# A change to a kernel

A Trainium2 kernel in Tile for eight cores. Each change is traced through the code before it is run; then its result is given, and at the end why.

## The inputs

From the reference program:

~~~python
D_MODEL = 2048
BATCH = 1
SEQ = 256
DEPTH = 2
PLE_DIM = 256
D_A = D_MODEL // 2
A_GROUPS = 8
CONV_A_WIDTH = 31
D_B = D_MODEL // 2
RG_HEADS = 8
RG_HEAD_DIM = D_B // RG_HEADS
CONV_B_WIDTH = 4
RG_C = 8.0
SB_HEADS = 16
SB_HEAD_DIM = D_MODEL // SB_HEADS
BLOCK_Q = 128
D_FF = 4 * D_MODEL
N_EVEN = (DEPTH + 1) // 2
N_ODD = DEPTH // 2
EPS = 1e-6
D_IN_REC = 2 * D_A + 2 * D_B
kernel_name = "hybrid_conformer_rglru_stickbreaking_trunk"
_drawn_inputs = setup_float32
def setup_float32(seed: int = 0) -> dict:
    key = jax.random.key(0)
    ks = jax.random.split(key, 32)
    f32 = jnp.float32
    nrm = lambda k, shape, fan_in: jax.random.normal(k, shape, f32) * (fan_in ** -0.5)
    gain = lambda k, shape: 1.0 + 0.05 * jax.random.normal(k, shape, f32)
    small = lambda k, shape: 0.02 * jax.random.normal(k, shape, f32)
    a_c = jax.random.uniform(ks[16], (N_EVEN, D_B), f32, 0.9, 0.999)
    a0 = a_c ** (1.0 / RG_C)
    rg_lambda = jnp.log(a0) - jnp.log1p(-a0)
    return {
        "x": jax.random.normal(ks[0], (BATCH, SEQ, D_MODEL), f32),
        "p": jax.random.normal(ks[1], (DEPTH, BATCH, SEQ, PLE_DIM), f32),
        "norm_mix_g": gain(ks[2], (DEPTH, D_MODEL)),
        "norm_mlp_g": gain(ks[3], (DEPTH, D_MODEL)),
        "norm_ple_g": gain(ks[4], (DEPTH, D_MODEL)),
        "norm_f_g": gain(ks[5], (D_MODEL,)),
        "w_in_rec": nrm(ks[6], (N_EVEN, D_MODEL, D_IN_REC), D_MODEL),
        "conv_a_w": nrm(ks[7], (N_EVEN, CONV_A_WIDTH, D_A), CONV_A_WIDTH),
        "conv_a_b": small(ks[8], (N_EVEN, D_A)),
        "ln_a_g": gain(ks[9], (N_EVEN, D_A)),
        "ln_a_b": small(ks[10], (N_EVEN, D_A)),
        "conv_b_w": nrm(ks[11], (N_EVEN, CONV_B_WIDTH, D_B), CONV_B_WIDTH),
        "conv_b_b": small(ks[12], (N_EVEN, D_B)),
        "w_rg_a": nrm(ks[13], (N_EVEN, RG_HEADS, RG_HEAD_DIM, RG_HEAD_DIM), RG_HEAD_DIM),
        "b_rg_a": small(ks[14], (N_EVEN, D_B)),
        "w_rg_x": nrm(ks[15], (N_EVEN, RG_HEADS, RG_HEAD_DIM, RG_HEAD_DIM), RG_HEAD_DIM),
        "b_rg_x": small(ks[17], (N_EVEN, D_B)),
        "rg_lambda": rg_lambda,
        "w_out_rec": nrm(ks[18], (N_EVEN, D_A + D_B, D_MODEL), D_A + D_B),
        "w_qkv": nrm(ks[19], (N_ODD, D_MODEL, 3 * D_MODEL), D_MODEL),
        "w_o_attn": nrm(ks[20], (N_ODD, D_MODEL, D_MODEL), D_MODEL),
        "w_mlp_up": nrm(ks[21], (DEPTH, D_MODEL, D_FF), D_MODEL),
        "w_mlp_down": nrm(ks[22], (DEPTH, D_FF, D_MODEL), D_FF),
        "w_ple_proj": nrm(ks[23], (DEPTH, PLE_DIM, D_MODEL), PLE_DIM),
        "w_ple_gate": nrm(ks[24], (DEPTH, D_MODEL, D_MODEL), D_MODEL),
    }
def setup_float32(seed=0):
    import zlib
    import numpy as np
    out = dict(_drawn_inputs(seed))
    spreads = {}
    factors = {'norm_ple_g': 7.326, 'conv_a_b': 3.157, 'ln_a_b': 6.832, 'b_rg_a': 52.824, 'b_rg_x': 29.04}
    for name, (base, spread) in spreads.items():
        noise = np.random.default_rng([zlib.crc32(name.encode()), seed]).standard_normal(out[name].shape)
        drawn = base * np.exp(spread * noise) if base else spread * noise
        out[name] = __import__('jax').numpy.asarray(drawn.astype(out[name].dtype))
    for name, factor in factors.items():
        out[name] = (out[name] * factor).astype(out[name].dtype)
    return out
def setup_inputs():
    return {k: jnp.asarray(v).astype(jnp.bfloat16) for k, v in setup_float32(0).items()}
~~~

## The kernel

This version passes the check below.

~~~python
from concourse import mybir
import concourse.bass as bass
from concourse import masks
ACT = mybir.ActivationFunctionType
ALU = mybir.AluOpType
AX = mybir.AxisListType
BF = mybir.dt.bfloat16
F32 = mybir.dt.float32
C8 = ("core_a", "core_b", "hbm")
G8 = [list(range(8))]
EPS = 1e-6
def input_shard_spec():
    return {
        "x": (None, None, "core_a"),
        "norm_mix_g": (None, "core_a"),
        "w_in_rec": (None, "core_a", ("core_b", "hbm")),
        "norm_mlp_g": (None, C8),
        "norm_ple_g": (None, C8),
        "norm_f_g": (C8,),
        "conv_a_w": (None, None, C8),
        "conv_a_b": (None, C8),
        "ln_a_g": (None, C8),
        "ln_a_b": (None, C8),
        "conv_b_w": (None, None, C8),
        "conv_b_b": (None, C8),
        "w_rg_a": (None, C8, None, None),
        "b_rg_a": (None, C8),
        "w_rg_x": (None, C8, None, None),
        "b_rg_x": (None, C8),
        "rg_lambda": (None, C8),
        "w_out_rec": (None, None, C8),
        "w_o_attn": (None, None, C8),
        "w_mlp_up": (None, None, C8),
        "w_ple_proj": (None, None, C8),
        "w_ple_gate": (None, None, C8),
    }
class K:
    def __init__(self, tc, ins, outs, pools, cc):
        self.tc, self.nc, self.ins, self.outs = tc, tc.nc, ins, outs
        self.p, self.pmm, self.ptp, self.psm, self.pacc = pools
        self.cc = cc
        self.wq = []
        self.gate = None
        self.stream = []
        self.semi = 0
    def t(self, shape, dt, name, tag=None):
        return self.p.tile(shape, dt, name=name, tag=tag or name)
    def ps(self, name, dt=F32, pool=None):
        pool = pool or self.pmm
        n = 512 if dt == F32 else 1024
        return pool.tile([128, n], dt, name=name, tag=pool.name)
    def mm(self, out, lhsT, rhs, first=True, last=True):
        return self.nc.tensor.matmul(out, lhsT=lhsT, rhs=rhs, start=first, stop=last)
    def after(self, d, prev):
        self.tc.add_manual_dep(
            d.ins, prev.ins.name,
            mybir.DependencyInfo(mybir.DependencyClass.Sync, mybir.DependencyReason.DATA),
            reason="weight stream order")
    def wload(self, out, in_, inflight=4):
        d = self.nc.sync.dma_start(out=out, in_=in_)
        if self.gate is not None:
            self.after(d, self.gate)
        if len(self.wq) >= inflight:
            self.after(d, self.wq[-inflight])
        self.wq.append(d)
        return d
    def add(self, name, tag, shape, src, store, pieces=4):
        st = {}
        kk = shape[1] // pieces
        for i in range(pieces):
            def go(i=i):
                if i == 0:
                    st["w"] = self.t(shape, BF, name, tag=tag) if tag is None or isinstance(tag, str) else tag
                    store.append(st["w"])
                a, b = i * kk, (i + 1) * kk
                self.wload(st["w"][:, a:b], src(a, b) if callable(src) else src[:, a:b])
            self.stream.append(go)
    def extra(self, fn):
        self.stream.append(fn)
    def pump(self, n):
        for _ in range(min(n, len(self.stream))):
            self.stream.pop(0)()
    def wload2(self, out, in_, n=4):
        kk = out.shape[1] // n
        for i in range(n):
            self.wload(out[:, i * kk:(i + 1) * kk], in_[:, i * kk:(i + 1) * kk])
    def sem(self):
        s = self.cc.sems[self.semi]
        self.semi += 1
        return s
    def gather(self, dst, src):
        s = self.sem()
        inc = self.cc.remote_dma_broadcast_einops(dst, src, remote_sem=s, repeat="R p f -> S p R f")
        self.cc.wait_inc(s, inc, acquire=[dst])
    def a2a(self, dst, src):
        s = self.sem()
        inc = self.cc.remote_dma_broadcast_einops(dst, src, remote_sem=s, rearrange="R p S f -> S p R f")
        self.cc.wait_inc(s, inc, acquire=[dst])
def kernel(tc, ins, outs):
    nc = tc.nc
    with (
        tc.sbuf_pool(name="sb", bufs=1) as p,
        tc.tile_pool(name="mm", bufs=4, space=bass.MemoryType.PSUM) as pmm,
        tc.tile_pool(name="tp", bufs=1, space=bass.MemoryType.PSUM) as ptp,
        tc.tile_pool(name="sm", bufs=1, space=bass.MemoryType.PSUM) as psm,
        tc.tile_pool(name="acc", bufs=2, space=bass.MemoryType.PSUM) as pacc,
    ):
        def mk(shape, dt, name):
            return p.tile(shape, dt, name=name, tag=name)
        XA = [mk([128, 8, 256], BF, f"xa{h}") for h in range(2)]
        XB = [mk([128, 8, 256], BF, f"xb{h}") for h in range(2)]
        RS = [mk([128, 8, 256], BF, f"rs{h}") for h in range(2)]
        BW = mk([128, 16, 256], BF, "bw")
        WQ = [mk([128, 16, 256], BF, f"wq{i}") for i in range(2)]
        P0 = mk([128, 8, 256], BF, "p0")
        XST = mk([128, 8, 2], F32, "xst")
        LNS = [mk([128, 8, 2], F32, f"lns{h}") for h in range(2)]
        ST = {(n, h): mk([128, 8, 1], F32, f"st{n}{h}") for n in ("h1", "h2", "h3", "h4", "h5", "h6") for h in range(2)}
        shared = [t[:] for t in XA + XB + RS + LNS + WQ + [BW, P0, XST]] + [t[:] for t in ST.values()]
        with tc.collective(replica_groups=G8, shared_outs=shared, sems=44) as cc:
            with tc.manual_schedule():
                body(K(tc, ins, outs, (p, pmm, ptp, psm, pacc), cc), XA, XB, RS, LNS, ST, BW, WQ, P0, XST)
def body(k, XA, XB, RS, LNS, ST, BW, WQ, P0, XST):
    nc, tc, ins = k.nc, k.tc, k.ins
    V, A, P, T = nc.vector, nc.scalar, nc.gpsimd, nc.tensor
    H2 = range(2)
    x = ins["x"]
    xn = k.t([128, 2, 1024], BF, "xn", tag="wqkv2")
    lam = k.t([128, 1], BF, "lam")
    prow0 = k.t([8, 128], BF, "prow0")
    prowA = k.t([35, 128], BF, "prowA")
    k.wload(xn[:, 0, :], x[0, 0:128, :])
    A.dma_start(out=lam[:], in_=ins["rg_lambda"].rearrange("o n -> n o"))
    A.dma_start(out=prow0[:], in_=ins["norm_mix_g"][0, :].rearrange("(r n) -> r n", n=128))
    A.dma_start(out=prowA[0:31, :], in_=ins["conv_a_w"][0])
    k.wload(xn[:, 1, :], x[0, 128:256, :])
    A.dma_start(out=prowA[31:35, :], in_=ins["conv_b_w"][0])
    identb = k.t([128, 128], BF, "identb")
    identf = k.t([128, 128], F32, "identf")
    onesb = k.t([128, 1], BF, "onesb")
    onesc = k.t([128, 1], F32, "onesc")
    onesm = k.t([128, 256], F32, "onesm")
    lneps = k.t([128, 2], F32, "lneps")
    mlow = k.t([128, 128], F32, "mlow")
    mupp = k.t([128, 128], F32, "mupp")
    masks.make_identity(nc, identb[:])
    wcount = [0]
    def warmup(n):
        wcount[0] += 1
        warm = k.ps(f"warm{wcount[0]}", F32, k.psm)
        for _ in range(n):
            k.mm(warm[:, 0:128], identb[:], identb[:])
    warmup(10)
    V.tensor_copy(identf[:], identb[:])
    V.memset(onesb[:], 1.0)
    V.memset(onesc[:], 1.0)
    V.memset(onesm[:], 1.0)
    V.memset(lneps[:, 0:1], 0.0)
    V.memset(lneps[:, 1:2], EPS / 8)
    neghalf = k.t([128, 1], F32, "neghalf")
    negone = k.t([128, 1], F32, "negone")
    V.memset(neghalf[:], -0.5)
    V.memset(negone[:], -1.0)
    yaP = k.t([128, 30 + 256], BF, "yaP")
    xrP = k.t([128, 4 + 256], BF, "xrP")
    V.memset(yaP[:, 0:30], 0.0)
    V.memset(xrP[:, 0:4], 0.0)
    winv = ins["w_in_rec"][0].rearrange("(k q) n -> q k n", q=128)
    win = [WQ[i][:].rearrange("p a b -> p (a b)").rearrange("p (k n) -> p k n", k=4) for i in H2]
    for kk in range(8):
        k.wload(win[kk // 4][:, kk % 4, :], winv[:, kk, :])
    pid = nc.sync.partition_id()
    own = (pid % 4) * 256
    prowB = k.t([6, 128], BF, "prowB")
    prowG = k.t([10, 128], BF, "prowG")
    xo = k.t([128, 2, 256], BF, "xo")
    pn = k.t([128, 2, 2, 256], BF, "pn", tag="jk")
    wpj = [k.t([128, 2, 256], BF, f"wpj{l}") for l in range(2)]
    wrg = k.t([128, 2, 128], BF, "wrg")
    gfb = k.t([128, 256], BF, "gfb")
    for i, nme in enumerate(["conv_a_b", "ln_a_g", "ln_a_b", "conv_b_b", "b_rg_a", "b_rg_x"]):
        P.dma_start(out=prowB[i:i + 1, :], in_=ins[nme][:, :])
    nc.sync.dma_start(out=prowG[8:10, :], in_=ins["norm_mix_g"][1, bass.ds(own, 256)].rearrange("(c n) -> c n", n=128))
    nc.sync.dma_start(out=wrg[:, 0, :], in_= ins["w_rg_a"][0, 0])
    nc.sync.dma_start(out=wrg[:, 1, :], in_= ins["w_rg_x"][0, 0])
    def wcol(src, name, store, tag=None):
        k.add(name, tag, [128, 16, 256], src.rearrange("(k q) n -> q k n", q=128), store)
    def wup(l, store):
        for j in range(4):
            k.add(f"up{l}_{j}", f"up{j}", [128, 16, 256], ins["w_mlp_up"][l].rearrange("(k q) n -> q k n", q=128)[:, :, j * 256:(j + 1) * 256], store)
    def wdown0(store):
        v = ins["w_mlp_down"][0].rearrange("(k q) n -> q k n", q=128)
        for j in range(4):
            k.add(f"dn0_{j}", f"dn{j}", [128, 8, 512], lambda a, b, j=j: v[:, bass.ds(pid * 8 + a, b - a), j * 512:(j + 1) * 512], store)
    def wdown1(store):
        v = ins["w_mlp_down"][1].rearrange("(R u q) n -> q R u n", R=8, q=128)
        for j in range(4):
            k.add(f"dn1_{j}", f"dn{j}", [128, 16, 256], lambda a, b, j=j: v[:, a % 8:a % 8 + b - a, 2 * j + a // 8, bass.ds(pid * 256, 256)], store)
    wout, up, dn, wg, wqkv, wo = [], ([], []), ([], []), [], [], []
    wcol(ins["w_out_rec"][0], "wout", wout, tag=BW)
    k.extra(lambda: nc.sync.dma_start(out=xo[:], in_=x[0, :, bass.ds(own, 256)].rearrange("(h t) n -> t h n", t=128)))
    wup(0, up[0])
    wdown0(dn[0])
    wcol(ins["w_ple_gate"][0], "wg0", wg)
    for l in range(2):
        k.extra(lambda l=l: k.wload(pn[:, l], ins["p"][l, 0].rearrange("(h t) n -> t h n", t=128)))
        k.extra(lambda l=l: k.wload(wpj[l][:], ins["w_ple_proj"][l].rearrange("(k q) n -> q k n", q=128)))
    qkvv = ins["w_qkv"][0].rearrange("(k q) (g n) -> q k g n", q=128, g=3)
    for g in range(3):
        k.add(f"wqkv{g}", WQ[g] if g < 2 else None, [128, 16, 256], qkvv[:, :, g, bass.ds(pid * 256, 256)], wqkv)
    wcol(ins["w_o_attn"][0], "wo", wo)
    wup(1, up[1])
    wdown1(dn[1])
    wcol(ins["w_ple_gate"][1], "wg1", wg, tag=BW)
    c8 = k.t([128, 2], F32, "c8")
    xs = k.t([128, 4], F32, "xs")
    xsp = k.t([128, 2], F32, "xsp")
    rx = k.t([128, 2], F32, "rx")
    junk = P0[:].rearrange("p r n -> p (r n)")
    junk2 = k.t([128, 512], BF, "junk2", tag="part1")
    A.activation(c8[:, 0:1], lam[:], ACT.Softplus, scale=-1.0)
    def xsq(h):
        A.activation(junk[:, 0:512], xn[:, h, 0:512], ACT.Square, scale=8192 ** -0.5, accum_out=xs[:, 2 * h:2 * h + 1])
    def xstat(h):
        V.scalar_tensor_tensor(junk2[:], xn[:, h, 512:1024], 1.0 / 8192, xn[:, h, 512:1024], op0=ALU.mult, op1=ALU.mult, accum_out=xs[:, 2 * h + 1:2 * h + 2])
    xsq(0)
    for h in H2:
        xstat(h)
    groups = [(V, 0, 4), (A, 4, 4)]
    pxt = [k.ps(f"pxt{b}", BF, k.pacc) for b in H2]
    def xtrans(h):
        for b, (_, k0, n) in enumerate(groups):
            for i in range(n):
                kk = k0 + i
                T.transpose(pxt[b][:, i * 256 + h * 128:i * 256 + h * 128 + 128], xn[:, h, kk * 128:(kk + 1) * 128], identb[:])
    g0 = k.t([128, 8], F32, "g0")
    parAb = k.t([128, 35], BF, "parAb")
    pt = k.ps("pt0", BF, k.ptp)
    xtrans(0)
    T.transpose(pt[:, 0:8], prow0[:], identb[0:8, 0:8])
    xtrans(1)
    pt2 = k.ps("pt2", BF, k.psm)
    T.transpose(pt2[:, 0:35], prowA[:], identb[0:35, 0:35])
    V.tensor_copy(g0[:], pt[:, 0:8])
    dga = k.t([128, 31, 128], BF, "dga", tag="wo")
    dgb = k.t([128, 4, 128], BF, "dgb")
    dgt = k.t([128, 2], BF, "dgt")
    def diags(dst, a, n):
        P.affine_select(out=dst, in_=parAb[:, a:a + n].unsqueeze(2).to_broadcast([128, n, 128]), compare_op=ALU.is_equal, fill=0.0, base=0, pattern=[[0, n], [-1, 128]], channel_multiplier=1)
    xT = k.t([128, 8, 256], BF, "xT", tag="wg0")
    for i in range(4):
        for b, (e, k0, n) in enumerate(groups):
            kk = k0 + i
            src = pxt[b][:, i * 256:(i + 1) * 256]
            if e is V:
                V.tensor_scalar(xT[:, kk, :], src, g0[:, kk:kk + 1], None, op0=ALU.mult)
            else:
                A.activation(xT[:, kk, :], src, ACT.Copy, scale=g0[:, kk:kk + 1])
    xsq(1)
    V.tensor_copy(parAb[:], pt2[:, 0:35])
    for h in H2:
        V.scalar_tensor_tensor(xsp[:, h:h + 1], xs[:, 2 * h:2 * h + 1], EPS / 8, xs[:, 2 * h + 1:2 * h + 2], op0=ALU.add, op1=ALU.add)
    k.gather(XST[:], xsp[:])
    diags(dgb[:], 31, 4)
    diags(dga[:, 0:16], 0, 16)
    V.tensor_reduce(xs[:, 0:2], XST[:].rearrange("p r s -> p s r"), op=ALU.add, axis=AX.X)
    P.tensor_tensor(rx[:], xs[:, 0:2], neghalf[:].to_broadcast([128, 2]), op=ALU.pow)
    diags(dga[:, 16:31], 16, 15)
    V.tensor_scalar(c8[:, 1:2], c8[:, 0:1], -4.0, None, op0=ALU.mult)
    V.tensor_scalar(c8[:, 0:1], c8[:, 0:1], 4.0, None, op0=ALU.mult)
    A.activation(dgt[:, 1:2], lam[:], ACT.Exp, scale=0.0)
    def bcast(val, name, n=1, pool=None):
        pb = k.ps("pb_" + name, F32, pool or k.psm)
        for i in range(n):
            k.mm(pb[:, i * 128:(i + 1) * 128], val[:, i:i + 1].to_broadcast([128, 128]), identf[:])
        return pb
    pu = [[k.ps(f"pu{h}{c}") for c in range(2)] for h in H2]
    upay = k.t([128, 2, 8, 128], BF, "upay", tag="dn3")
    UR = [RS[h][:].rearrange("p r n -> p (r n)")[:, 0:1024].rearrange("p (r n) -> p r n", r=8) for h in H2]
    def umm(h, kk):
        for c in range(2):
            k.mm(pu[h][c][:], xT[:, kk, h * 128:(h + 1) * 128], win[kk // 4][:, kk % 4, c * 512:(c + 1) * 512], kk == 0, kk == 7)
    def usend(h):
        A.activation(upay[:, h, 4:8, :].rearrange("p s n -> p (s n)"), pu[h][1][:], ACT.Copy, scale=rx[:, h:h + 1])
        k.gate = V.tensor_scalar(upay[:, h, 0:4, :].rearrange("p s n -> p (s n)"), pu[h][0][:], rx[:, h:h + 1], None, op0=ALU.mult)
        s = k.sem()
        inc = k.cc.remote_dma_broadcast_einops(UR[h], upay[:, h], remote_sem=s, rearrange="R p S f -> S p R f")
        k.cc.wait_inc(s, inc, acquire=[UR[h]])
    k.pump(2)
    for h, kk in ((0, 0), (1, 0), (0, 1), (1, 1), (0, 2), (1, 2), (0, 3), (1, 3), (0, 4), (0, 5), (1, 4), (0, 6), (0, 7)):
        umm(h, kk)
    usend(0)
    k.pump(3)
    parB = k.t([128, 6], F32, "parB")
    parG = k.t([128, 10], F32, "parG")
    parH = k.t([128, 6], F32, "parH")
    pt = k.ps("pt1", BF, k.ptp)
    T.transpose(pt[:, 0:6], prowB[:], identb[0:6, 0:6])
    V.tensor_copy(parB[:], pt[:, 0:6])
    V.tensor_scalar(parH[:], parB[:], 0.5, None, op0=ALU.mult)
    for kk in range(5, 7):
        umm(1, kk)
    def pc(i):
        return parB[:, i:i + 1] if i < 6 else parG[:, i - 6:i - 5]
    ya = [k.t([128, 128], F32, f"ya{h}") for h in H2]
    yq = [k.t([128, 128], BF, f"yq{h}") for h in H2]
    lnp = [k.t([128, 2], F32, f"lnp{h}") for h in H2]
    buf = {n: k.t([128, 256], F32, n, tag=t) for n, t in (("sg", "as0"), ("xcf", "ap0"), ("sA", "am1"), ("sB", "gk1"), ("th", "gk0"), ("gq", "gt1"), ("gr", "gt0"), ("hs", "ap1"), ("rg1", "as1"))}
    rg0 = k.t([128, 256], F32, "rg0", tag="part0")
    xcb = k.t([128, 256], BF, "xcb")
    hc = [slice(0, 128), slice(128, 256)]
    def B(n, h):
        return buf[n][:, hc[h]]
    pra, prr, pcb, pca, pgt = {}, {}, {}, {}, {}
    def recv(h):
        prr[h] = k.ps(f"prr{h}", F32, k.pacc)
        pra[h] = k.ps(f"pra{h}", F32, k.pacc)
        def turned(dst, g):
            for i in range(2):
                k.mm(dst, UR[h][:, g + 4 * i, :], identb[:], i == 0, i == 1)
        turned(prr[h][:, 0:128], 2)
        V.tensor_copy(xrP[:, 4 + h * 128:132 + h * 128], prr[h][:, hc[0]])
        turned(pra[h][:, 128:256], 1)
        turned(pra[h][:, 0:128], 0)
        turned(pra[h][:, 256:384], 3)
        A.activation(B("sg", h), pra[h][:, 128:256], ACT.Tanh, scale=0.5)
    def gated(h):
        V.scalar_tensor_tensor(yaP[:, 30 + h * 128:158 + h * 128], B("sg", h), 1.0, pra[h][:, 0:128], op0=ALU.add, op1=ALU.mult)
    def conv_b(h):
        pcb[h] = k.ps(f"pcb{h}")
        for i in range(4):
            k.mm(pcb[h][:, 0:128], dgb[:, i, :], xrP[:, h * 128 + i + 1:h * 128 + i + 129], i == 0, i == 3)
        V.tensor_scalar(xcb[:, hc[h]], pcb[h][:, 0:128], pc(3), None, op0=ALU.add)
        A.copy(B("gr", h), pra[h][:, 256:384])
        A.activation(B("xcf", h), pcb[h][:, 0:128], ACT.Identity, scale=0.5, bias=parH[:, 3:4])
    def conv_a(h, a, b):
        if a == 0:
            pca[h] = k.ps(f"pca{h}")
        for i in range(a, b):
            k.mm(pca[h][:, 0:128], dga[:, i, :], yaP[:, h * 128 + i:h * 128 + i + 128], i == 0, i == 30)
    def gates(h):
        ps = k.ps(f"pgt{h}")
        for j in range(2):
            k.mm(ps[:, hc[j]], wrg[:, j, :], xcb[:, hc[h]])
        A.activation(rg0[:, hc[h]], ps[:, hc[0]], ACT.Tanh, scale=0.5, bias=parH[:, 4:5])
        A.activation(B("sA", h), rg0[:, hc[h]], ACT.Exp, scale=c8[:, 1:2], bias=c8[:, 1:2])
        A.activation(B("th", h), rg0[:, hc[h]], ACT.Tanh, scale=c8[:, 0:1], bias=c8[:, 0:1])
        A.activation(B("rg1", h), ps[:, hc[1]], ACT.Tanh, scale=0.5, bias=parH[:, 5:6])
    def gelu_a(h):
        V.scalar_tensor_tensor(B("gq", h), B("gr", h), 0.044715, B("gr", h), op0=ALU.mult, op1=ALU.mult)
        V.scalar_tensor_tensor(B("gq", h), B("gq", h), 1.0, B("gr", h), op0=ALU.add, op1=ALU.mult)
    def gelu_t(h):
        A.activation(B("gq", h), B("gq", h), ACT.Tanh, scale=0.7978845608028654)
    def lru(h):
        V.tensor_tensor(B("sB", h), B("sA", h), B("sA", h), op=ALU.mult)
        V.scalar_tensor_tensor(B("th", h), B("sB", h), 1.0, B("th", h), op0=ALU.add, op1=ALU.mult)
        V.scalar_tensor_tensor(B("xcf", h), B("rg1", h), 1.0, B("xcf", h), op0=ALU.add, op1=ALU.mult)
    def root(h):
        A.activation(dgt[:, 1:2], lam[:], ACT.Sqrt, scale=0.0)
        A.activation(B("th", h), B("th", h), ACT.Sqrt)
        A.activation(dgt[:, 0:1], lam[:], ACT.Exp, scale=0.0)
    def scan(h):
        V.tensor_tensor(B("xcf", h), B("xcf", h), B("th", h), op=ALU.mult)
        V.tensor_tensor_scan(B("hs", h), B("sA", h), B("xcf", h), buf["hs"][:, 127:128] if h else 0.0, op0=ALU.mult, op1=ALU.add)
    ypay = [k.t([128, 2, 128], BF, f"ypay{h}", tag=f"pay{h}") for h in H2]
    def ymul(h):
        V.scalar_tensor_tensor(B("gr", h), B("gq", h), 1.0, B("gr", h), op0=ALU.add, op1=ALU.mult)
        V.scalar_tensor_tensor(ypay[h][:, 1, :], B("gr", h), 0.5, B("hs", h), op0=ALU.mult, op1=ALU.mult)
    def conv_ev(h):
        V.tensor_scalar(ya[h][:], pca[h][:, 0:128], 0.5, pc(0), op0=ALU.mult, op1=ALU.add)
        V.tensor_tensor(yq[h][:], ya[h][:], ya[h][:], op=ALU.mult)
    def ln_send(h):
        pl = k.ps(f"pls{h}")
        k.mm(pl[:, 0:1], ya[h][:], onesc[:])
        k.mm(pl[:, 1:2], yq[h][:], onesb[:])
        k.gate = V.scalar_tensor_tensor(lnp[h][:], pl[:, 0:2], 1.0 / 1024, lneps[:], op0=ALU.mult, op1=ALU.add)
        k.gather(LNS[h][:], lnp[h][:])
    s_ = [k.t([128, 2], F32, f"lnr{h}") for h in H2]
    q_ = [k.t([128, 1], F32, f"lnq{h}") for h in H2]
    m_ = [k.t([128, 1], F32, f"lnm{h}") for h in H2]
    z_ = [k.t([128, 128], F32, f"lnz{h}") for h in H2]
    pln = {}
    lnv = [k.t([128, 128], F32, f"lnv{h}", tag=f"hT{h}b") for h in H2]
    def ln_col(h, i, val, pool):
        pln[h, i] = k.ps(f"pln{h}{i}", F32, pool)
        k.mm(pln[h, i][:, 0:128], val.to_broadcast([128, 128]), identf[:])
    def ln_a(h):
        V.tensor_reduce(s_[h][:], LNS[h][:].rearrange("p r s -> p s r"), op=ALU.add, axis=AX.X)
        V.scalar_tensor_tensor(m_[h][:], s_[h][:, 0:1], s_[h][:, 0:1], s_[h][:, 1:2], op0=ALU.mult, op1=ALU.subtract)
        V.tensor_scalar(m_[h][:], m_[h][:], -1.0, EPS, op0=ALU.mult, op1=ALU.max)
        P.tensor_tensor(q_[h][:], m_[h][:], neghalf[:], op=ALU.pow)
        ln_col(h, 0, s_[h][:, 0:1], k.ptp)
    def ln_b(h):
        ln_col(h, 1, q_[h][:, 0:1], k.psm)
    def ln_z(h):
        z = z_[h]
        V.tensor_tensor(z[:], z[:], pln[h, 1][:, 0:128], op=ALU.mult)
        A.activation(B("sg", h), z[:], ACT.Tanh, bias=parH[:, 2:3], scale=parH[:, 1:2])
    def ln_c(h):
        V.tensor_tensor(z_[h][:], ya[h][:], pln[h, 0][:, 0:128], op=ALU.subtract)
    def ln_o(h):
        z, v = z_[h], lnv[h]
        V.tensor_scalar(v[:], z[:], parH[:, 1:2], parH[:, 2:3], op0=ALU.mult, op1=ALU.add)
        k.gate = V.scalar_tensor_tensor(ypay[h][:, 0, :], B("sg", h), 1.0, v[:], op0=ALU.add, op1=ALU.mult)
    def ysend(h):
        k.gather(XA[h][:], ypay[h][:].rearrange("p c t -> p (c t)"))
    umm(1, 7)
    usend(1)
    k.pump(6)
    recv(0)
    gated(0)
    P.dma_start(out=prowG[0:4, :], in_=ins["norm_mlp_g"].rearrange("l (c n) -> (l c) n", n=128))
    P.dma_start(out=prowG[4:8, :], in_=ins["norm_ple_g"].rearrange("l (c n) -> (l c) n", n=128))
    masks.make_lower_triangular(nc, mlow[:], 1.0, diag=False)
    conv_b(0)
    conv_a(0, 0, 10)
    gates(0)
    conv_a(0, 10, 24)
    gelu_a(0)
    gelu_t(0)
    recv(1)
    lru(0)
    conv_a(0, 24, 31)
    gated(1)
    conv_ev(0)
    root(0)
    conv_b(1)
    ln_send(0)
    k.pump(2)
    conv_a(1, 0, 8)
    gates(1)
    scan(0)
    ymul(0)
    conv_a(1, 8, 26)
    ln_a(0)
    ln_c(0)
    conv_a(1, 26, 31)
    ln_b(0)
    conv_ev(1)
    ln_z(0)
    ln_send(1)
    hT = [k.t([128, 2, 128], F32, f"hT0_{h}", tag=f"hT{h}a") for h in H2]
    pto = k.ps("pto", BF, k.pacc)
    for h in H2:
        for c in range(2):
            T.transpose(pto[:, h * 256 + c * 128:h * 256 + (c + 1) * 128], xo[:, h, c * 128:(c + 1) * 128], identb[:])
    pt = k.ps("pt3", BF, k.pacc)
    T.transpose(pt[:, 0:10], prowG[:], identb[0:10, 0:10])
    ln_o(0)
    ysend(0)
    k.pump(2)
    warmup(20)
    lru(1)
    root(1)
    ln_a(1)
    gelu_a(1)
    gelu_t(1)
    V.tensor_copy(hT[0][:].rearrange("p c t -> p (c t)"), pto[:, 0:256])
    V.tensor_copy(parG[:], pt[:, 0:10])
    ln_c(1)
    ln_b(1)
    scan(1)
    ymul(1)
    ln_z(1)
    ln_o(1)
    ysend(1)
    k.pump(2)
    V.tensor_copy(hT[1][:].rearrange("p c t -> p (c t)"), pto[:, 256:512])
    V.tensor_scalar(mupp[:], mlow[:], -1.0, 1.0, op0=ALU.mult, op1=ALU.add)
    pT = [k.t([128, 2, 256], BF, f"pT{l}") for l in range(2)]
    projT = k.t([128, 2, 256], F32, "projT")
    projK = k.t([128, 2, 256], F32, "projK")
    projG = k.t([128, 2, 256], F32, "projG")
    def p_trans(l):
        pt = k.ps(f"ptp{l}", BF, k.ptp)
        for c in range(2):
            for h in H2:
                T.transpose(pt[:, c * 256 + h * 128:c * 256 + h * 128 + 128], pn[:, l, h, c * 128:(c + 1) * 128], identb[:])
        V.tensor_copy(pT[l][:].rearrange("p c t -> p (c t)"), pt[:, 0:512])
    def p_proj(l):
        ps = k.ps(f"pj{l}")
        for j in range(2):
            for kk in range(2):
                if l == 0:
                    k.mm(ps[:, j * 256:(j + 1) * 256], wpj[0][:, kk, j * 128:(j + 1) * 128], pT[0][:, kk, :], kk == 0, kk == 1)
                else:
                    k.mm(ps[:, j * 256:(j + 1) * 256], pT[1][:, kk, j * 128:(j + 1) * 128], wpj[1][:, kk, :], kk == 0, kk == 1)
        A.copy((projT, projK)[l][:].rearrange("p c t -> p (c t)"), ps[:, 0:512])
    def p_gain():
        for h in H2:
            V.tensor_tensor(projG[:, h, :], projK[:, h, :], gfb[:], op=ALU.mult)
    GM = {"h1": 6, "h2": 10, "h3": 14, "h4": 8, "h5": 12}
    def scaled(h, nm):
        hg = k.t([128, 2, 128], F32, f"hg{nm}{h}", tag=f"hg{h}")
        for c in range(2):
            A.activation(hg[:, c, :], hT[h][:, c, :], ACT.Copy, scale=pc(GM[nm] + c))
        return hg
    def send_c(h, nm, c, delta, dst, hg, st):
        if c == 0:
            st["pay"] = k.t([128, 2, 128], BF, f"pay{nm}{h}", tag=f"pay{h}")
            st["new"] = k.t([128, 2, 128], F32, f"hT{nm}{h}", tag=f"hT{h}" + ("b" if nm in ("h1", "h3", "h5") else "a"))
            st["sq"] = k.t([128, 2, 128], BF, f"sq{nm}{h}", tag=f"sq{h}")
        pay, new, sq = st["pay"], st["new"], st["sq"]
        d = V.scalar_tensor_tensor(pay[:, c, :], delta, pc(GM[nm] + c), hg[:, c, :], op0=ALU.mult, op1=ALU.add)
        if c == 0:
            k.gate = d
        else:
            k.gather(dst[:], pay[:].rearrange("p c t -> p (c t)"))
        V.tensor_tensor(new[:, c, :], delta, hT[h][:, c, :], op=ALU.add)
        d = A.activation(sq[:, c, :], new[:, c, :], ACT.Square)
        if c == 1:
            hT[h] = new
            sqs[h] = sq, d
    def send(h, nm, delta, dst, hg):
        st = {}
        for c in range(2):
            send_c(h, nm, c, delta[c], dst, hg, st)
    sqs = [None, None]
    def stats(h, nm):
        sq, k.gate = sqs[h]
        pl = k.ps(f"pst{nm}{h}", F32, k.psm)
        for c in range(2):
            k.mm(pl[:, 0:1], sq[:, c, :], onesb[:], c == 0, c == 1)
        sp = k.t([128, 1], F32, f"sp{nm}{h}", tag=f"sp{h}")
        V.tensor_scalar(sp[:], pl[:, 0:1], 1.0 / 2048, EPS / 8, op0=ALU.mult, op1=ALU.add)
        k.gather(ST[nm, h][:], sp[:])
    hls = {}
    def tokpow(h, nm, e, name):
        m = k.t([128, 1], F32, f"ms{nm}{h}", tag=f"ms{h}")
        V.tensor_reduce(m[:], ST[nm, h][:].rearrange("p r s -> p (r s)"), op=ALU.add, axis=AX.X)
        r = k.t([128, 1], F32, f"{name}{nm}{h}", tag=f"{name}{h}")
        P.tensor_tensor(r[:], m[:], (neghalf if e == -0.5 else negone)[:], op=ALU.pow)
        hl = k.t([128, 2], BF, f"{name}hl{nm}{h}", tag=f"{name}hl{h}")
        P.tensor_copy(hl[:, 0:1], r[:])
        P.tensor_tensor(hl[:, 1:2], r[:], hl[:, 0:1], op=ALU.subtract)
        hls[h, nm] = hl
        return r
    def rstd_of(h, nm):
        return tokpow(h, nm, -0.5, "rstd")
    def bc_sb(val, h, nm):
        pb = k.ps("pb_" + nm + str(h), F32, k.psm)
        for i in range(2):
            k.mm(pb[:, 0:128], hls[h, nm][:, i:i + 1].to_broadcast([128, 128]), identb[:], i == 0, i == 1)
        b = k.t([128, 128], F32, f"bc{nm}{h}", tag=f"bc{h}")
        A.copy(b[:], pb[:, 0:128])
        return b
    def bc3(b, n):
        return b[:].unsqueeze(1).to_broadcast([128, n, 128])
    def colmm(h, w, X, name, mid=None):
        ps = [k.ps(f"{name}{c}") for c in range(2)]
        for c in range(2):
            for kk in range(16):
                k.mm(ps[c][:, 0:128], w[:, kk, c * 128:(c + 1) * 128], X(kk), kk == 0, kk == 15)
                if mid and c == 1 and kk == 7:
                    mid()
        return [q[:, 0:128] for q in ps]
    def xk(buf, h):
        return lambda kk: buf[h][:, kk // 2, (kk % 2) * 128:(kk % 2) * 128 + 128]
    def xy(buf, h):
        return lambda kk: buf[h][:, kk % 8, (kk // 8) * 128:(kk // 8) * 128 + 128]
    hid = {}
    def upu(l, h, u, mid=None):
        X = xk(XB, h)
        if (l, h) not in hid:
            hid[l, h] = k.t([128, 8, 128], BF, f"hid{l}{h}", tag=f"hid{h}")
        j, m = divmod(u, 2)
        ps = k.ps(f"pup{l}{h}{u}")
        for kk in range(16):
            k.mm(ps[:, 0:128], up[l][j][:, kk, m * 128:(m + 1) * 128], X(kk), kk == 0, kk == 15)
            if kk == 7 and mid:
                mid()
        r = k.t([128, 128], F32, f"rel{l}{h}{u}", tag=f"rel{u % 2}")
        A.activation(r[:], ps[:, 0:128], ACT.Relu)
        V.tensor_tensor(hid[l, h][:, u, :], r[:], r[:], op=ALU.mult)
    part = {}
    evac = {}
    prev = {}
    def dnu(l, h, u, mid=None):
        if (l, h) not in part:
            part[l, h] = P0[:].rearrange("p r n -> p (r n)").rearrange("p (m t) -> p m t", m=16) if h == 0 else k.t([128, 16, 128], BF, f"part{l}{h}", tag=f"part{h}")
        j, o = u // 2, (u % 2) * 2
        w = lambda m, kk: dn[l][j][:, kk, (o + m) * 128:(o + m + 1) * 128]
        if u == 0:
            pss = [k.ps(f"pdn{l}{h}{u}{m}") for m in range(2)]
            for m, kk in [(0, i) for i in range(7)] + [(1, i) for i in range(7)] + [(0, 7), (1, 7)]:
                k.mm(pss[m][:, 0:128], w(m, kk), hid[l, h][:, kk, :], kk == 0, kk == 7)
            for m in range(2):
                V.tensor_tensor(part[l, h][:, m, :], pss[m][:, 0:128], inv[h][:], op=ALU.mult)
            return
        ps = k.ps(f"pdn{l}{h}{u}")
        for m in range(2):
            for kk in range(8):
                k.mm(ps[:, m * 128:(m + 1) * 128], w(m, kk), hid[l, h][:, kk, :], kk == 0, kk == 7)
            if m == 0 and mid:
                mid()
        prev[l, h] = evac.get((l, h))
        evac[l, h] = V.tensor_tensor(part[l, h][:, 2 * u:2 * u + 2, :], ps[:, 0:256].rearrange("p (m t) -> p m t", m=2), bc3(inv[h], 2), op=ALU.mult)
    HG = [[BW[:, 0:8, :], BW[:, 8:16, :], RS[0][:, :, :], P0[:, :, :]],
          [WQ[i][:, c * 8:(c + 1) * 8, :] for i in range(2) for c in range(2)]]
    acc = {}
    def hsend(h, j):
        k.gather(HG[h][j], hid[1, h][:, 2 * j:2 * j + 2, :].rearrange("p u t -> p (u t)"))
    def dcol(h, j, c):
        if (h, c) not in acc:
            acc[h, c] = k.ps(f"pD{h}{c}", F32, k.pacc)
        for i in range(16):
            R, u = i % 8, i // 8
            k.mm(acc[h, c][:, 0:128], dn[1][j][:, i, c * 128:(c + 1) * 128], HG[h][j][:, R, u * 128:(u + 1) * 128], j == 0 and i == 0, j == 3 and i == 15)
        if j == 3:
            t = k.t([128, 128], F32, f"dl{h}{c}", tag=f"lnz{c}")
            V.tensor_tensor(t[:], acc[h, c][:, 0:128], inv[h][:], op=ALU.mult)
            if c == 0:
                acc[h] = {}
            send_c(h, "h5", c, t[:], XA[h], hg5[h], acc[h])
    hg5 = {}
    def rs_send(l, h):
        k.gate = prev[l, h]
        k.a2a(RS[h][:], part[l, h][:, :, :].rearrange("p (r c) t -> p r (c t)", r=8))
    def rs_sum(l, h):
        ps = [k.ps(f"prs{l}{h}{c}") for c in range(2)]
        for c in range(2):
            for r in range(8):
                k.mm(ps[c][:, 0:128], identb[:], RS[h][:, r, c * 128:(c + 1) * 128], r == 0, r == 7)
        return [q[:, 0:128] for q in ps]
    vals = {}
    def prep(h, nm, e=-0.5):
        vals[h, nm] = tokpow(h, nm, e, "rstd" if e == -0.5 else "inv")
    def stage_B(h):
        hg = scaled(h, "h1")
        ps = colmm(h, wout[0], xy(XA, h), f"pB{h}")
        send(h, "h1", ps, XB[h], hg)
    inv = {}
    def invb(h, nm):
        inv[h] = bc_sb(vals[h, nm], h, nm)
    def after_mlp(l, h, nm):
        hg = scaled(h, nm)
        ps = rs_sum(l, h)
        send(h, nm, ps, XA[h], hg)
    rbs = {}
    def rb(h, nm):
        r = vals[h, nm]
        rbs[h, nm] = (r, bc_sb(r, h, nm))
    def stage_gate0(h):
        hg = scaled(h, "h3")
        prep(h, "h2")
        ps = colmm(h, wg[0], xk(XA, h), f"pE{h}", mid=lambda: rb(h, "h2"))
        t = k.t([128, 2, 128], F32, f"gt{h}")
        b = rbs[h, "h2"][1]
        for c in range(2):
            V.tensor_tensor(t[:, c, :], ps[c], b[:], op=ALU.mult)
            A.activation(t[:, c, :], t[:, c, :], ACT.Sigmoid)
        for c in range(2):
            V.tensor_tensor(t[:, c, :], t[:, c, :], projT[:, c, h * 128:(h + 1) * 128], op=ALU.mult)
        send(h, "h3", [t[:, 0, :], t[:, 1, :]], XB[h], hg)
    qT = [k.t([128, 2, 128], BF, f"qT{h}") for h in H2]
    kT = k.t([128, 2, 256], BF, "kT")
    vv = [k.t([128, 256], BF, f"vv{h}") for h in H2]
    def stage_q(h):
        prep(h, "h3")
        psq = colmm(h, wqkv[0], xk(XB, h), f"pq{h}")
        rb(h, "h3")
        for c in range(2):
            V.tensor_tensor(qT[h][:, c, :], psq[c], rbs[h, "h3"][1][:], op=ALU.mult)
    def stage_k(h):
        psk = colmm(h, wqkv[1], xk(XB, h), f"pk{h}")
        for c in range(2):
            V.tensor_tensor(kT[:, c, h * 128:(h + 1) * 128], psk[c], rbs[h, "h3"][1][:], op=ALU.mult)
    pvs = {}
    def stage_v(h, a, b):
        X = xk(XB, h)
        if a == 0:
            pvs[h] = k.ps(f"pv{h}")
        for kk in range(a, b):
            k.mm(pvs[h][:, 0:256], X(kk), wqkv[2][:, kk, :], kk == 0, kk == 15)
        if b == 16:
            A.activation(vv[h][:], pvs[h][:, 0:256], ACT.Copy, scale=rbs[h, "h3"][0][:])
    att = {}
    def attn_scores(h):
        nk = (h + 1) * 128
        ps = k.ps(f"pz{h}")
        for c in range(2):
            k.mm(ps[:, c * nk:(c + 1) * nk], qT[h][:, c, :], kT[:, c, 0:nk])
        s = k.t([128, 2, nk], F32, f"as{h}")
        m = k.t([128, 2, nk], F32, f"am{h}")
        sc = 1.0 / 128 ** 0.5
        z = ps[:, 0:2 * nk]
        A.activation(m[:].rearrange("p c n -> p (c n)"), z, ACT.Sigmoid, scale=-sc)
        A.activation(s[:].rearrange("p c n -> p (c n)"), z, ACT.Sigmoid, scale=sc)
        d = slice(nk - 128, nk)
        V.tensor_tensor(m[:, :, d], m[:, :, d], bc3(mupp, 2), op=ALU.max)
        V.tensor_tensor(s[:, :, d], s[:, :, d], bc3(mlow, 2), op=ALU.mult)
        pr = k.t([128, 2, nk], F32, f"ap{h}")
        V.memset(pr[:, :, nk - 1:nk], 1.0)
        for c in range(2):
            V.tensor_tensor_scan(pr[:, c, 0:nk - 1][:, ::-1], m[:, c, 1:nk][:, ::-1], onesm[:, 0:nk - 1], 1.0, op0=ALU.mult, op1=ALU.mult)
        w = k.t([128, 2, nk], BF, f"aw{h}")
        V.tensor_tensor(w[:], s[:], pr[:], op=ALU.mult)
        att[h] = w
    def attn_wt(h):
        w = att[h]
        nb = h + 1
        pt = k.ps(f"pwt{h}", BF, k.ptp)
        for c in range(2):
            for b in range(nb):
                o = (c * nb + b) * 128
                T.transpose(pt[:, o:o + 128], w[:, c, b * 128:(b + 1) * 128], identb[:])
        wT = k.t([128, 2 * nb, 128], BF, f"wT{h}")
        k.gate = A.copy(wT[:].rearrange("p b t -> p (b t)"), pt[:, 0:2 * nb * 128])
        att[h] = wT
    def attn_out(h):
        wT = att[h]
        nb = h + 1
        po = k.ps(f"po{h}")
        for c in range(2):
            for b in range(nb):
                k.mm(po[:, c * 128:(c + 1) * 128], vv[b][:, c * 128:(c + 1) * 128], wT[:, c * nb + b, :], b == 0, b == nb - 1)
        pay = k.t([128, 2, 128], BF, f"opay{h}", tag=f"pay{h}")
        V.tensor_copy(pay[:].rearrange("p c t -> p (c t)"), po[:, 0:256])
        k.gather(XA[h][:], pay[:].rearrange("p c t -> p (c t)"))
    def stage_wo(h):
        hg = scaled(h, "h4")
        ps = colmm(h, wo[0], xk(XA, h), f"pH{h}")
        send(h, "h4", ps, XB[h], hg)
    h5 = [None, None]
    h5g = [None, None]
    def turn(h):
        pt = k.ps(f"ph5{h}", F32, k.ptp)
        for c in range(2):
            T.transpose(pt[:, c * 128:(c + 1) * 128], hT[h][:, c, :], identf[:])
        h5[h] = k.t([128, 256], F32, f"h5{h}")
        A.copy(h5[h][:], pt[:, 0:256])
        h5g[h] = k.t([128, 256], F32, f"h5g{h}")
        V.tensor_tensor(h5g[h][:], h5[h][:], gfb[:], op=ALU.mult)
    def stage_gate1(h):
        X = xk(XA, h)
        s = k.t([128, 256], F32, f"gk{h}")
        u = k.t([128, 256], F32, f"as{h}_k", tag=f"as{h}")
        pay = k.t([128, 256], BF, f"fpay{h}", tag=f"pay{h}")
        sp = k.t([128, 3], F32, f"sp6{h}")
        jk = k.t([128, 256], BF, f"jk{h}", tag="jk")
        prep(h, "h5")
        r = vals[h, "h5"]
        def tail(c):
            cs = slice(c * 128, (c + 1) * 128)
            V.tensor_tensor(s[:, cs], s[:, cs], projK[:, h, cs], op=ALU.mult)
            V.tensor_tensor(s[:, cs], s[:, cs], h5[h][:, cs], op=ALU.add)
        for c in range(2):
            cs = slice(c * 128, (c + 1) * 128)
            ps = k.ps(f"pK{h}{c}")
            for kk in range(16):
                k.mm(ps[:, 0:128], X(kk), wg[1][:, kk, cs], kk == 0, kk == 15)
            A.activation(s[:, cs], ps[:, 0:128], ACT.Sigmoid, scale=r[:])
            V.tensor_tensor(u[:, cs], s[:, cs], projG[:, h, cs], op=ALU.mult)
            V.tensor_tensor(pay[:, cs], u[:, cs], h5g[h][:, cs], op=ALU.add)
            if c == 0:
                tail(0)
        k.gather(XB[h][:], pay[:])
        tail(1)
        return h, s, sp, jk
    def gate1_stats(h, s, sp, jk):
        for c in range(2):
            cs = slice(c * 128, (c + 1) * 128)
            A.activation(jk[:, cs], s[:, cs], ACT.Square, scale=2048 ** -0.5, accum_out=sp[:, c:c + 1])
        V.scalar_tensor_tensor(sp[:, 2:3], sp[:, 0:1], EPS / 8, sp[:, 1:2], op0=ALU.add, op1=ALU.add)
        k.gather(ST["h6", h][:], sp[:, 2:3])
    def finish(h):
        r = rstd_of(h, "h6")
        o = P0[:].rearrange("p r n -> p (r n)") if h == 0 else k.t([128, 2048], BF, f"o{h}", tag=f"part{h}")
        for c in range(4):
            cs = slice(c * 512, (c + 1) * 512)
            V.tensor_scalar(o[:, cs], XB[h][:, c * 2:(c + 1) * 2, :].rearrange("p r n -> p (r n)"), r[:], None, op0=ALU.mult)
            (A if c % 2 else nc.sync).dma_start(out=k.outs[0][0, h * 128:(h + 1) * 128, cs], in_=o[:, cs])
    def U(l, h, *us, mid=None):
        for i, u in enumerate(us):
            upu(l, h, u, mid if i == len(us) - 1 else None)
    def D(l, h, *us, mid=None):
        for i, u in enumerate(us):
            dnu(l, h, u, mid if i == len(us) - 1 else None)
    def st(h, nm):
        return lambda: stats(h, nm)
    stage_B(0)
    k.pump(1)
    stage_B(1)
    A.activation(dgt[:, 1:2], lam[:], ACT.Sigmoid)
    k.pump(26)
    warmup(6)
    U(0, 0, 0, mid=st(0, "h1"))
    U(0, 0, 1, 2, mid=st(1, "h1"))
    U(0, 0, 3)
    prep(0, "h1", -1.0)
    U(0, 0, 4)
    prep(1, "h1", -1.0)
    U(0, 0, 5)
    invb(0, "h1")
    U(0, 0, 6)
    invb(1, "h1")
    U(0, 0, 7)
    D(0, 0, 0, 1)
    U(0, 1, 0)
    D(0, 0, 2, 3)
    U(0, 1, 1)
    D(0, 0, 4, 5)
    U(0, 1, 2)
    D(0, 0, 6, 7)
    rs_send(0, 0)
    P.dma_start(out=gfb[:], in_=ins["norm_f_g"].rearrange("(o n) -> o n", o=1).to_broadcast([128, 256]))
    k.pump(4)
    U(0, 1, 3, 4, 5)
    after_mlp(0, 0, "h2")
    p_trans(0)
    U(0, 1, 6, 7, mid=st(0, "h2"))
    k.pump(8)
    p_proj(0)
    D(0, 1, 0)
    stage_gate0(0)
    D(0, 1, 1, 2)
    stats(0, "h3")
    k.pump(12)
    D(0, 1, 3)
    stage_q(0)
    stage_k(0)
    stage_v(0, 0, 4)
    attn_scores(0)
    stage_v(0, 4, 16)
    D(0, 1, 4)
    attn_wt(0)
    D(0, 1, 5)
    attn_out(0)
    k.pump(1)
    D(0, 1, 6, 7)
    rs_send(0, 1)
    k.pump(1)
    p_trans(1)
    warmup(6)
    p_proj(1)
    stage_wo(0)
    after_mlp(0, 1, "h2")
    warmup(8)
    stats(0, "h4")
    warmup(8)
    stats(1, "h2")
    k.pump(7)
    U(1, 0, 0, 1)
    hsend(0, 0)
    stage_gate0(1)
    prep(0, "h4", -1.0)
    U(1, 0, 2, 3)
    stats(1, "h3")
    hsend(0, 1)
    k.pump(10)
    U(1, 0, 4)
    p_gain()
    stage_q(1)
    stage_k(1)
    stage_v(1, 0, 4)
    attn_scores(1)
    stage_v(1, 4, 16)
    U(1, 0, 5)
    hsend(0, 2)
    U(1, 0, 6)
    attn_wt(1)
    U(1, 0, 7)
    attn_out(1)
    hsend(0, 3)
    k.pump(2)
    dcol(0, 0, 0)
    dcol(0, 0, 1)
    dcol(0, 1, 0)
    stage_wo(1)
    dcol(0, 1, 1)
    dcol(0, 2, 0)
    stats(1, "h4")
    k.pump(100)
    dcol(0, 2, 1)
    invb(0, "h4")
    hg5[0] = scaled(0, "h5")
    U(1, 1, 0, 1)
    hsend(1, 0)
    U(1, 1, 2, 3)
    hsend(1, 1)
    prep(1, "h4", -1.0)
    dcol(0, 3, 0)
    dcol(0, 3, 1)
    U(1, 1, 4, 5)
    hsend(1, 2)
    stats(0, "h5")
    turn(0)
    invb(1, "h4")
    U(1, 1, 6, 7)
    hsend(1, 3)
    g1 = stage_gate1(0)
    hg5[1] = scaled(1, "h5")
    dcol(1, 0, 0)
    gate1_stats(*g1)
    dcol(1, 0, 1)
    dcol(1, 1, 0)
    dcol(1, 1, 1)
    finish(0)
    dcol(1, 2, 0)
    dcol(1, 2, 1)
    dcol(1, 3, 0)
    dcol(1, 3, 1)
    warmup(10)
    stats(1, "h5")
    turn(1)
    warmup(14)
    g1 = stage_gate1(1)
    gate1_stats(*g1)
    finish(1)
~~~

## The check

Each version is built for the chip and then run in the instruction-level simulator with its race detector on. The run must end, and the outputs must be finite and agree with the reference within bounds. A version can fail by a data race, a semaphore race, a deadlock, NaN or inf, wrong values, a read of memory that it has not written, or a refusal by the build. The simulator fills memory that was never written with NaN and refuses most reads of bytes that still belong to an earlier tile. Tile gives a tile its slot at its first write; tiles of one tag take their slots in the order in which the code first writes them, while other ready work may be reordered; a deadlock over slots is found when the kernel is built.

## Change 1, to the kernel above

~~~diff
--- before.py
+++ after.py
@@ -166,11 +166,9 @@
     V.memset(yaP[:, 0:30], 0.0)
     V.memset(xrP[:, 0:4], 0.0)
     winv = ins["w_in_rec"][0].rearrange("(k q) n -> q k n", q=128)
-    win = [WQ[i][:].rearrange("p a b -> p (a b)").rearrange("p (k n) -> p k n", k=4) for i in H2]
+    win = [k.t([128, 4, 1024], BF, f"win{i}", tag=f"up{i + 2}") for i in H2]
     for kk in range(8):
         k.wload(win[kk // 4][:, kk % 4, :], winv[:, kk, :])
-    pid = nc.sync.partition_id()
-    own = (pid % 4) * 256
     prowB = k.t([6, 128], BF, "prowB")
     prowG = k.t([10, 128], BF, "prowG")
     xo = k.t([128, 2, 256], BF, "xo")
@@ -180,11 +178,15 @@
     gfb = k.t([128, 256], BF, "gfb")
     for i, nme in enumerate(["conv_a_b", "ln_a_g", "ln_a_b", "conv_b_b", "b_rg_a", "b_rg_x"]):
         P.dma_start(out=prowB[i:i + 1, :], in_=ins[nme][:, :])
-    nc.sync.dma_start(out=prowG[8:10, :], in_=ins["norm_mix_g"][1, bass.ds(own, 256)].rearrange("(c n) -> c n", n=128))
-    nc.sync.dma_start(out=wrg[:, 0, :], in_= ins["w_rg_a"][0, 0])
-    nc.sync.dma_start(out=wrg[:, 1, :], in_= ins["w_rg_x"][0, 0])
+    P.dma_start(out=wrg[:, 0, :], in_=ins["w_rg_a"][0, 0])
+    P.dma_start(out=wrg[:, 1, :], in_=ins["w_rg_x"][0, 0])
     def wcol(src, name, store, tag=None):
         k.add(name, tag, [128, 16, 256], src.rearrange("(k q) n -> q k n", q=128), store)
+    wout, up, dn, wg, wqkv, wo = [], ([], []), ([], []), [], [], []
+    wcol(ins["w_out_rec"][0], "wout", wout, tag=BW)
+    k.pump(3)
+    pid = nc.sync.partition_id()
+    own = (pid % 4) * 256
     def wup(l, store):
         for j in range(4):
             k.add(f"up{l}_{j}", f"up{j}", [128, 16, 256], ins["w_mlp_up"][l].rearrange("(k q) n -> q k n", q=128)[:, :, j * 256:(j + 1) * 256], store)
@@ -196,8 +198,7 @@
         v = ins["w_mlp_down"][1].rearrange("(R u q) n -> q R u n", R=8, q=128)
         for j in range(4):
             k.add(f"dn1_{j}", f"dn{j}", [128, 16, 256], lambda a, b, j=j: v[:, a % 8:a % 8 + b - a, 2 * j + a // 8, bass.ds(pid * 256, 256)], store)
-    wout, up, dn, wg, wqkv, wo = [], ([], []), ([], []), [], [], []
-    wcol(ins["w_out_rec"][0], "wout", wout, tag=BW)
+    k.extra(lambda: nc.sync.dma_start(out=prowG[8:10, :], in_=ins["norm_mix_g"][1, bass.ds(own, 256)].rearrange("(c n) -> c n", n=128)))
     k.extra(lambda: nc.sync.dma_start(out=xo[:], in_=x[0, :, bass.ds(own, 256)].rearrange("(h t) n -> t h n", t=128)))
     wup(0, up[0])
     wdown0(dn[0])
@@ -216,7 +217,7 @@
     xs = k.t([128, 4], F32, "xs")
     xsp = k.t([128, 2], F32, "xsp")
     rx = k.t([128, 2], F32, "rx")
-    junk = P0[:].rearrange("p r n -> p (r n)")
+    junk = k.t([128, 512], BF, "junk", tag="part0")
     junk2 = k.t([128, 512], BF, "junk2", tag="part1")
     A.activation(c8[:, 0:1], lam[:], ACT.Softplus, scale=-1.0)
     def xsq(h):
@@ -286,7 +287,6 @@
         s = k.sem()
         inc = k.cc.remote_dma_broadcast_einops(UR[h], upay[:, h], remote_sem=s, rearrange="R p S f -> S p R f")
         k.cc.wait_inc(s, inc, acquire=[UR[h]])
-    k.pump(2)
     for h, kk in ((0, 0), (1, 0), (0, 1), (1, 1), (0, 2), (1, 2), (0, 3), (1, 3), (0, 4), (0, 5), (1, 4), (0, 6), (0, 7)):
         umm(h, kk)
     usend(0)
@@ -338,10 +338,13 @@
             pca[h] = k.ps(f"pca{h}")
         for i in range(a, b):
             k.mm(pca[h][:, 0:128], dga[:, i, :], yaP[:, h * 128 + i:h * 128 + i + 128], i == 0, i == 30)
-    def gates(h):
-        ps = k.ps(f"pgt{h}")
-        for j in range(2):
-            k.mm(ps[:, hc[j]], wrg[:, j, :], xcb[:, hc[h]])
+    def gates(h, part=None, ps=None):
+        if part != 1:
+            ps = k.ps(f"pgt{h}")
+            for j in range(2):
+                k.mm(ps[:, hc[j]], wrg[:, j, :], xcb[:, hc[h]])
+        if part == 0:
+            return ps
         A.activation(rg0[:, hc[h]], ps[:, hc[0]], ACT.Tanh, scale=0.5, bias=parH[:, 4:5])
         A.activation(B("sA", h), rg0[:, hc[h]], ACT.Exp, scale=c8[:, 1:2], bias=c8[:, 1:2])
         A.activation(B("th", h), rg0[:, hc[h]], ACT.Tanh, scale=c8[:, 0:1], bias=c8[:, 0:1])
@@ -351,10 +354,12 @@
         V.scalar_tensor_tensor(B("gq", h), B("gq", h), 1.0, B("gr", h), op0=ALU.add, op1=ALU.mult)
     def gelu_t(h):
         A.activation(B("gq", h), B("gq", h), ACT.Tanh, scale=0.7978845608028654)
-    def lru(h):
+    def lru(h, i):
+        if i == 1:
+            V.scalar_tensor_tensor(B("xcf", h), B("rg1", h), 1.0, B("xcf", h), op0=ALU.add, op1=ALU.mult)
+            return
         V.tensor_tensor(B("sB", h), B("sA", h), B("sA", h), op=ALU.mult)
         V.scalar_tensor_tensor(B("th", h), B("sB", h), 1.0, B("th", h), op0=ALU.add, op1=ALU.mult)
-        V.scalar_tensor_tensor(B("xcf", h), B("rg1", h), 1.0, B("xcf", h), op0=ALU.add, op1=ALU.mult)
     def root(h):
         A.activation(dgt[:, 1:2], lam[:], ACT.Sqrt, scale=0.0)
         A.activation(B("th", h), B("th", h), ACT.Sqrt)
@@ -406,7 +411,7 @@
         k.gather(XA[h][:], ypay[h][:].rearrange("p c t -> p (c t)"))
     umm(1, 7)
     usend(1)
-    k.pump(6)
+    k.pump(4)
     recv(0)
     gated(0)
     P.dma_start(out=prowG[0:4, :], in_=ins["norm_mlp_g"].rearrange("l (c n) -> (l c) n", n=128))
@@ -419,16 +424,17 @@
     gelu_a(0)
     gelu_t(0)
     recv(1)
-    lru(0)
+    lru(0, 0)
     conv_a(0, 24, 31)
+    conv_ev(0)
+    lru(0, 1)
     gated(1)
-    conv_ev(0)
     root(0)
     conv_b(1)
     ln_send(0)
     k.pump(2)
     conv_a(1, 0, 8)
-    gates(1)
+    ps_g = gates(1, 0)
     scan(0)
     ymul(0)
     conv_a(1, 8, 26)
@@ -438,6 +444,7 @@
     ln_b(0)
     conv_ev(1)
     ln_z(0)
+    gates(1, 1, ps_g)
     ln_send(1)
     hT = [k.t([128, 2, 128], F32, f"hT0_{h}", tag=f"hT{h}a") for h in H2]
     pto = k.ps("pto", BF, k.pacc)
@@ -450,21 +457,21 @@
     ysend(0)
     k.pump(2)
     warmup(20)
-    lru(1)
+    lru(1, 0)
     root(1)
     ln_a(1)
+    lru(1, 1)
     gelu_a(1)
     gelu_t(1)
     V.tensor_copy(hT[0][:].rearrange("p c t -> p (c t)"), pto[:, 0:256])
     V.tensor_copy(parG[:], pt[:, 0:10])
     ln_c(1)
     ln_b(1)
+    ln_z(1)
     scan(1)
     ymul(1)
-    ln_z(1)
     ln_o(1)
     ysend(1)
-    k.pump(2)
     V.tensor_copy(hT[1][:].rearrange("p c t -> p (c t)"), pto[:, 256:512])
     V.tensor_scalar(mupp[:], mlow[:], -1.0, 1.0, op0=ALU.mult, op1=ALU.add)
     pT = [k.t([128, 2, 256], BF, f"pT{l}") for l in range(2)]
@@ -779,10 +786,11 @@
     def st(h, nm):
         return lambda: stats(h, nm)
     stage_B(0)
-    k.pump(1)
+    k.pump(2)
+    warmup(20)
     stage_B(1)
+    k.pump(29)
     A.activation(dgt[:, 1:2], lam[:], ACT.Sigmoid)
-    k.pump(26)
     warmup(6)
     U(0, 0, 0, mid=st(0, "h1"))
     U(0, 0, 1, 2, mid=st(1, "h1"))
~~~

### Trace

1. Hunks in order.
   - `win` leaves `WQ` for tiles under tags `up2` and `up3`. `pid`/`own` move down.
   - The `prowG[8:10]` load becomes a stream item, and the two `wrg` loads go from `nc.sync` to `P`.
   - `wcol(... "wout" ... tag=BW)` and `k.pump(3)` now come before `pid`.
   - `junk` leaves `P0` for tag `part0`.
   - `k.pump(2)` before the `umm` loop goes; `pump(6)` becomes `pump(4)`.
   - `gates` splits into PE part 0 and ACT part 1, and `lru` splits in two.
   - `conv_ev(0)` moves ahead of `gated(1)`, and `ln_z(1)` ahead of `scan(1)`.
   - The `pump(2)` after `ysend(1)` goes. After `stage_B(0)` come `pump(2)` and `warmup(20)`; after `stage_B(1)` comes `pump(29)`.

2. Does `win` fit and give its slot back? `[128, 4, 1024]` BF is 8192 bytes per partition; `up{l}_{j}` `[128, 16, 256]` BF is also 8192, so the tags do not grow. The order of first writes is `win0`, `up0_2`, `up1_2` under `up2`, and likewise under `up3`. The last reads are `umm(0, 7)` and `umm(1, 7)`. When is `up0_2` first written? The stream count in the next step decides.

3. Stream items: wout 4, `prowG` 1, `xo` 1, up0 16, dn0 16, wg0 4, then pn/wpj 4, and so on.
   - Early `pump(3)`: wout pieces 0 to 2.
   - `pump(3)` after `usend(0)`: wout piece 3, `prowG`, `xo`.
   - `pump(4)` after `usend(1)`: `up0_0`.
   - `pump(2)` after `ln_send(0)` and after `ysend(0)`: `up0_1`.
   - `pump(2)` after `stage_B(0)`: `up0_2` pieces 0 and 1, long after `umm(1, 7)`.
   
   The slot wait points backwards, so no cycle forms.

4. Are all weights traced before use? Old total before `U(0, 0, 0)`: 2+3+6+2+2+2+1+26 = 44. New: 3+3+4+2+2+2+29 = 45, with one extra item in the list. The remainder is therefore identical: wout, up0, dn0, wg0 are in, plus three pn/wpj items. All four `wout` pieces are traced before `stage_B(0)`, and `up[0][3]` is appended within `pump(29)`. Later pumps meet the same items as before.

5. The early `pump(3)`: does anything it names not exist yet? `go` uses `tag` BW, which is a tile and not a string, so `st["w"]` is `BW`. `wout` is assigned one line earlier, and its source has no `pid`. `k.gate` is None and `wq` holds ten loads, so only the in-flight edge to `wq[-4]` is added. `BW`'s other users, `HG[0]` and `wg1`, come far later. The lambdas with `pid` and `own` are queued after both are assigned.

6. `prowG[8:10]`: who writes before the read? The transpose `pt3` reads all 10 rows. The stream item writes 8 and 9 in the second pump, and the `P.dma_start` lines write 0:4 and 4:8 after `recv(0)`, all traced ahead of `pt3`. `xo` is loaded in the same pump, before `pto`. On the sync queue both stand behind wout piece 3, gated on the V op of `usend(0)`; that op depends on `pu[0]` and `rx`, neither of which needs these loads. No cycle.

7. `wrg` on `P`: a plain bf16 DMA, no cast, no transpose, legal on SWDGE. Its reader is `gates(0)`, later in the trace, so Tile places the wait.

8. `junk` and `rg0` share `part0`: 512×2 = 1024 and 256×4 = 1024 bytes, so no growth. Does the tag have a third user? `dnu` uses `P0` for `h == 0`, as does `finish`, so `part{h}` there means `part1`. `junk` is last written in `xsq(1)` and never read; `rg0` is first written in `gates(0)`. `P0` now meets its first write at `part[0, 0]`, ahead of `rs_send(0, 0)`; `WQ` meets its first at the `wqkv0` and `wqkv1` loads, ahead of `stage_q`. Neither has a reader left behind under the old role.

9. PSUM: does a `pgt1` held longer starve pool `mm` (4 slots)? The first writes run pu00, pu01, pu10, pu11, pcb0, pca0, pgt0, pcb1, pls0, pca1, pgt1, pls1. Between `gates(1, 0)` and `gates(1, 1, ps_g)` the code opens only `pln00` in `tp` and `pln01` in `sm`. `pls1` comes after part 1, with pcb1 and pls0 already consumed. Each tile has its own bank, so PE filling pca1 while ACT reads pgt1 is no collision.

10. Does ACT now wait on something that waits on it? Part 1 follows `ln_z(0)`, whose tanh waits on the multiply, on `pln01`, and so on the `LNS[0]` gather. That gather needs `conv_ev(0)` and the `ln_send(0)` products. `gates(1, 1)` outputs `sA`, `th`, `rg1` for half 1, which are read only by `lru(1, *)`, `root(1)` and `scan(1)`, all later. In `gates(0)`, `part` is None: the matmuls run and the return is skipped. The parameter hides the later dictionary only inside `gates`.

11. Values after the `lru` split. Half 0: `lru(0, 0)` makes `th`, `lru(0, 1)` makes `xcf`, and both precede `scan(0)`. Half 1: `lru(1, 0)`, `root(1)`, `lru(1, 1)`, then `scan(1)`, where `th` alone feeds `root`. `scan(1)` takes `hs` column 127 from `scan(0)`. All four calls pass an index.

12. `conv_ev(0)` before `gated(1)`: `conv_a(0, 24, 31)` reads `yaP` columns up to 157, and `gated(1)` writes 158 to 285, so they are disjoint; `conv_a(1, ...)` still follows `gated(1)`. The pending `pra1` is read by `gated(1)` and `conv_b(1)`, both before `pt3` claims an `acc` slot. `ln_z(1)` still follows `ln_c(1)` and `ln_b(1)` and precedes `ln_o(1)`, with `sg` half 1 already consumed by `gated(1)`.

13. `warmup(20)` opens an `sm` tile after `pln11`, whose reader `ln_z(1)` is traced earlier. It writes one bank, reads `identb`, and nobody reads the result. `pump(29)` is gated on the `stage_B(1)` product, which needs only `wout` and `XA[1]`. `upay` (`dn3`) and `xT` (`wg0`) are consumed before those tags are rewritten.

14. No fault came out. The riskiest new access is the load of `up0_2`/`up0_3` over `win`, closed by the first-write order and by `umm(1, 7)` standing ahead of those pumps. Next is the held `pgt1`, closed by no other `mm` tile opening in between. The forecast is that the version passes.

Verdict before the run: it passes the check (chance of passing: 90 in 100).

### Result

The version passed the check.

## Why change 1 passed

A near version read memory that it had not written, or went out of bounds:

~~~text
concourse.bass_interp.WorkerFailure: Worker process crashed during simulation: 2 (exit code 1), 3 (exit code 1), 5 (exit code 1), 6 (exit code 1), 7 (exit code 1), 8 (exit code 1)
Worker 2 raised RuntimeError: Attempt to read data for sbuf tensor dn1_2_2252 (id: 235) accessed memory that's potentially conflicting with
- dn0_2_749 (line 47, id: 128)
~~~

From that version to this one:

~~~diff
--- before.py
+++ after.py
@@ -790,5 +790,5 @@
     warmup(20)
     stage_B(1)
-    k.pump(27)
+    k.pump(29)
     A.activation(dgt[:, 1:2], lam[:], ACT.Sigmoid)
     warmup(6)
~~~

The easiest place to break is `dcol(0, 2, 0)`, which reads all 16 slices of `dn1_2`. Each stream item must be traced before the code that reads its bytes, because a read traced ahead of its load has no writer to wait for.

In the stream, wout is items 1 to 4, `prowG` 5, `xo` 6, up0 7 to 22, dn0 23 to 38, wg0 39 to 42, pn/wpj 43 to 46, wqkv 47 to 58, wo 59 to 62, up1 63 to 78, and dn1 79 to 94. So `dn1_2` is 87 to 90.

Up to `U(0, 0, 0)` the pumps are 3+3+4+2+2+2+29 = 45. Then 4, 8, 12, 1, 1, 7, 10 and 2 follow, giving 90 when `dcol(0, 2, 0)` is traced. The last piece is in, with no item to spare. The passing kernel stood equally tight at 89, its list lacking the `prowG` item.

With `k.pump(27)` the total is 88. Pieces 2 and 3 of `dn1_2` (slices 8 to 15) come only in `k.pump(100)`, after the read. Those bytes still belong to `dn0_2`, which shares tag `dn2`; the message names exactly that pair. The order rule comes from the code, the refusal from the message. What a chip would compute there is not run.

The trace in hindsight. The forecast was right. Step 4 decided it: 44 old and 45 new items, with one item added to the list, leave the same remainder. Both sums recount correctly. Two details are false, and neither changes the outcome. Step 2 gives `umm(0, 7)` and `umm(1, 7)` as the last reads, but both read only `win1`; `win0`, under `up2`, is last read by `umm(1, 3)`, which is earlier still. Step 13 says that the gate of `pump(29)` needs only `wout` and `XA[1]`, but the gating op also reads `hg`, made from `hT[1]`, and `parG`; the `xo` and `prowG` loads behind these are traced earlier, so no cycle forms.

Step 4 stopped at `U(0, 0, 0)` and took the later pumps by equality with the earlier kernel. It did not carry the count to 90 at `dcol(0, 2, 0)`, where the margin is zero. Step 14 ranked `up0_2` over `win` and the held `pgt1` as riskiest; the near version shows the tight place was the pump total. The pass settles, for the checker, the doubts about the `win` slots and the split `gates`. No step rested on left-out lines.

To carry over. When a change moves or adds items in a hand-pumped load stream, number the items and carry the running total to every later read, here to `dcol(0, 2, 0)`, because a read traced before its load has no writer to wait for, and the simulator refuses most such reads where the bytes still belong to an earlier tile.
